# A change to a kernel

A Trainium2 kernel in Tile for eight cores. Each change is traced through the code before it is run; then its result is given, and at the end why.

## The inputs

From the reference program:

~~~python
D_MODEL = 1024
BATCH = 1
SEQ = 512
DEPTH = 1
HEAD_DIM = 64
A_Q_HEADS = 8
A_KV_HEADS = 2
A_GROUP = A_Q_HEADS // A_KV_HEADS
B_GROUPS = ((128, 1), (512, 4), (2048, 16))
B_HEADS_PER_GROUP = 4
B_HEADS = B_HEADS_PER_GROUP * len(B_GROUPS)
GRID_W = 64
ROPE_THETA = 10000.0
Q_BLOCK = 128
N_EXPERTS = 16
EXPERT_FF = 1024
EC_CAPACITY_FACTOR = 2
NORM_EPS = 1e-6
NEG_INF = -1e30
A_Q_W = A_Q_HEADS * HEAD_DIM
A_KV_W = A_KV_HEADS * HEAD_DIM
B_W = B_HEADS * HEAD_DIM
B_OUT_W = B_HEADS_PER_GROUP * HEAD_DIM
N_IN = A_Q_W + 2 * A_KV_W + 3 * B_W + 2 * D_MODEL
kernel_name = "hybrid_gqa2drope_dilated_alibi_ecmoe"
_drawn_inputs = setup_float32
def setup_float32(seed: int = 0) -> dict:
    key = jax.random.key(0)
    ks = jax.random.split(key, 16)
    f32 = jnp.float32
    nrm = lambda k, shape, fan_in: jax.random.normal(k, shape, f32) * (fan_in ** -0.5)
    gain = lambda k, shape: 1.0 + 0.02 * jax.random.normal(k, shape, f32)
    return {
        "x": jax.random.normal(ks[0], (BATCH, SEQ, D_MODEL), f32),
        "norm1_g": gain(ks[1], (DEPTH, D_MODEL)),
        "w_in": nrm(ks[2], (DEPTH, D_MODEL, N_IN), D_MODEL),
        "b_gates": 0.1 * jax.random.normal(ks[3], (DEPTH, 2 * D_MODEL), f32),
        "q_norm_g": gain(ks[4], (DEPTH, HEAD_DIM)),
        "k_norm_g": gain(ks[5], (DEPTH, HEAD_DIM)),
        "w_o_a": nrm(ks[6], (DEPTH, A_Q_W, D_MODEL), A_Q_W),
        "w_o_b": nrm(ks[7], (DEPTH, B_OUT_W, D_MODEL), B_OUT_W),
        "w_out": nrm(ks[8], (DEPTH, D_MODEL, D_MODEL), D_MODEL),
        "norm2_g": gain(ks[9], (DEPTH, D_MODEL)),
        "w_router": nrm(ks[10], (DEPTH, D_MODEL, N_EXPERTS), D_MODEL),
        "w_gate": nrm(ks[11], (DEPTH, N_EXPERTS, D_MODEL, EXPERT_FF), D_MODEL),
        "w_up": nrm(ks[12], (DEPTH, N_EXPERTS, D_MODEL, EXPERT_FF), D_MODEL),
        "w_down": nrm(ks[13], (DEPTH, N_EXPERTS, EXPERT_FF, D_MODEL), EXPERT_FF),
        "normf_g": gain(ks[14], (D_MODEL,)),
    }
def setup_float32(seed=0):
    import zlib
    import numpy as np
    out = dict(_drawn_inputs(seed))
    spreads = {}
    factors = {'norm1_g': 7.175,
     'b_gates': 7.675,
     'q_norm_g': 8.0,
     'k_norm_g': 8.0,
     'norm2_g': 3.278,
     'normf_g': 2.876}
    for name, (base, spread) in spreads.items():
        noise = np.random.default_rng([zlib.crc32(name.encode()), seed]).standard_normal(out[name].shape)
        drawn = base * np.exp(spread * noise) if base else spread * noise
        out[name] = __import__('jax').numpy.asarray(drawn.astype(out[name].dtype))
    for name, factor in factors.items():
        out[name] = (out[name] * factor).astype(out[name].dtype)
    return out
def setup_inputs():
    return {k: jnp.asarray(v).astype(jnp.bfloat16) for k, v in setup_float32(0).items()}
~~~

## The kernel

This version passes the check below.

~~~python
import numpy as np
import ml_dtypes
import concourse.bass as bass
from concourse import mybir
F32 = mybir.dt.float32
BF = mybir.dt.bfloat16
F16 = mybir.dt.float16
ALU = mybir.AluOpType
ACT = mybir.ActivationFunctionType
AX = mybir.AxisListType
G8 = [list(range(8))]
W8 = ("core_a", "core_b", "hbm")
EPS = 1e-6
NB = 928
def input_shard_spec():
    return {
        "w_o_a": (None, None, W8),
        "w_o_b": (None, None, W8),
        "w_gate": (None, W8, None, None),
        "w_up": (None, W8, None, None),
        "w_down": (None, W8, None, None),
    }
def _u_of():
    i = np.arange(4)[:, None]
    p = np.arange(128)[None, :]
    return 256 * (i >> 1) + 4 * (p & 63) + 2 * (i & 1) + (p >> 6)
def _tables():
    u = _u_of()
    bf = ml_dtypes.bfloat16
    dist = np.full((128, 2, NB), 1e30, np.float32)
    for i in range(2):
        q = u[i][:, None]
        col = 0
        for gi, tiles, n in ((1, (i, i + 2), 128), (2, (i, i + 2), 128), (0, (0, 1), 128), (0, (2, 3), 80)):
            dil = (1, 4, 16)[gi]
            for t in tiles:
                d = np.abs(q - u[t][None, :n])
                ok = (d % dil == 0) & (d <= 64 * dil)
                dist[:, i, col:col + n] = np.where(ok, d, 1e30)
                col += n
        assert col == NB
    assert (dist[:, 0, 0:512] == dist[:, 1, 0:512]).all()
    dist = np.concatenate([dist[:, 0, 0:512], dist[:, 0, 512:], dist[:, 1, 512:]], 1).astype(bf)
    slopes = np.exp2(-8.0 * np.arange(1, 13, dtype=np.float32) / 12).reshape(3, 4)
    eye = np.eye(128, dtype=np.float32)
    slp = np.zeros((4, 128, 3), np.float32)
    for j in range(4):
        for q, g in enumerate((1, 2, 0)):
            slp[j, :, q] = np.float32(-8.0) * slopes[g, j]
    rev = eye[::-1].copy()
    rope = np.zeros((2, 128, 2, 4, 64), np.float32)
    for s in range(2):
        t = (u if s == 0 else 511 - u).T
        inv = (1.0 / (10000.0 ** (np.arange(0, 32, 2, dtype=np.float32) / np.float32(32)))).astype(np.float32)
        ar = (t // 64).astype(np.float32)[:, :, None] * inv
        ac = (t % 64).astype(np.float32)[:, :, None] * inv
        rope[s, :, 0] = np.concatenate([np.cos(ar), np.cos(ar), np.cos(ac), np.cos(ac)], -1)
        rope[s, :, 1] = np.concatenate([-np.sin(ar), np.sin(ar), -np.sin(ac), np.sin(ac)], -1)
    permb = np.stack([eye, rev]).astype(bf)
    z = np.zeros_like(eye)
    perm16 = np.stack([np.concatenate([eye, eye, z], 1), np.concatenate([rev, z, rev], 1)]).astype(np.float16)
    tw = u.reshape(-1)
    L = np.where(tw[None, :] < tw[:, None], -1e-37, 0).astype(np.float32)
    L = L.reshape(4, 128, 512).transpose(1, 0, 2).astype(bf)
    m = np.arange(128)
    sel0 = (m[:, None] == m[None, :] % 64).astype(np.float32)
    sel1 = (m[:, None] == 64 + m[None, :] % 64).astype(np.float32)
    iota = np.broadcast_to(np.arange(64, dtype=np.float32)[None], (128, 64))
    esel = np.zeros((2, 258), np.float32)
    esel[0, 0:128] = 1
    esel[1, 128:256] = 1
    esel[0, 256] = 1
    esel[1, 257] = 1
    return dict(dist=dist, slp=slp, rope=rope, permb=permb, perm16=perm16, L=np.ascontiguousarray(L), esel=esel, identb=np.concatenate([eye, iota, sel0, sel1], 1).astype(bf))
def kernel(tc, ins, outs):
    nc = tc.nc
    T = {k: nc.inline_tensor(v, name="tab_" + k) for k, v in _tables().items()}
    x, w_in, out = ins["x"], ins["w_in"], outs[0]
    sync, act, dve, pool, pe = nc.sync, nc.scalar, nc.vector, nc.gpsimd, nc.tensor
    pid = sync.partition_id()
    s_, j_, kv_ = pid & 1, (pid >> 1) & 3, (pid >> 2) & 1
    pid_a = act.partition_id()
    sa_, kva_ = pid_a & 1, (pid_a >> 2) & 1
    cdyn = (pid >> 1) & 1
    ns_ = 1 - s_
    pperm = tc.sbuf_pool(name="perm", bufs=1)
    P0 = pperm.__enter__()
    ps_cm = tc.psum_pool(name="ps", bufs=1)
    PS = ps_cm.__enter__()
    def sm(name, dt=F32):
        return PS.tile([128, 512] if dt == F32 else [128, 1024], dt, name=name, tag="sm", bufs=8)
    def pe_warm(n):
        scratch = sm("scratch")
        for _ in range(n):
            pe.matmul(scratch[:], identb, Lt[:, 0, :], start=True, stop=True, skip_group_check=True)
    wg = P0.tile([128, 2, 8, 1024], BF, name="wg")
    wu0 = P0.tile([128, 8, 1024], BF, name="wu0")
    wo = P0.tile([128, 8, 1024], BF, name="wo")
    wu1 = P0.tile([128, 8, 1024], BF, name="wu1")
    c32 = P0.tile([128, 256], F32, name="c32")
    identi = P0.tile([128, 448], BF, name="identi")
    identb, iota = identi[:, 0:128], identi[:, 128:192]
    gcol = P0.tile([128, 16], F32, name="gcol")
    mhalf = P0.tile([128, 16], F32, name="mhalf")
    mixr = P0.tile([128, 8, 64], F16, name="mixr")
    mixT = P0.tile([128, 512], F16, name="mixT")
    xo = P0.tile([128, 512], BF, name="xo")
    g2b = P0.tile([128, 512], BF, name="g2b")
    gfb = P0.tile([128, 512], BF, name="gfb")
    wr = P0.tile([128, 8, 16], BF, name="wr")
    Lt = P0.tile([128, 4, 512], BF, name="Lt")
    esel = P0.tile([2, 258], F32, name="esel")
    wrg = P0.tile([128, 8, 16], F32, name="wrg")
    ident32, pairm, sel0, sel1 = (c32[:, 0:128], c32[:, 128:256], identi[:, 192:320], identi[:, 320:448])
    dve.memset(mhalf[:], -0.5)
    p1cm = tc.sbuf_pool(name="ph1", bufs=1)
    P1 = p1cm.__enter__()
    xr = P1.tile([128, 4, 1024], BF, name="xr")
    permb = P1.tile([128, 128], BF, name="permb")
    perm32 = P1.tile([128, 128], F32, name="perm32")
    perm16 = P1.tile([128, 384], F16, name="perm16")
    vecs = P1.tile([16, 128], BF, name="vecs")
    bgv = P1.tile([2, 128], BF, name="bgv")
    warm = P1.tile([128, 8], F32, name="warm")
    act.activation(warm[:], mhalf[:, 0:8], ACT.Exp)
    wraw = P1.tile([128, 8, 768], BF, name="wraw")
    wB = w_in[0, :, 768:3072].rearrange("(k p) (a j c) -> p k a j c", p=128, j=4, c=64)
    wA = w_in[0, :, 0:768].rearrange("(k p) (a c) -> p k a c", p=128, c=64)
    xv = x.rearrange("b (h n c e) d -> (b h) c e n d", h=2, n=64, c=2, e=2)
    act.dma_start(out=identi[:], in_=T["identb"][:, :])
    act.dma_start(out=permb[:], in_=T["permb"][bass.ds(sa_, 1), :, :].rearrange("a p f -> (a p) f"))
    pool.dma_start(out=vecs[0:8, :], in_=ins["norm1_g"][0].rearrange("(k p) -> k p", p=128))
    pool.dma_start(out=vecs[8:16, :], in_=ins["norm2_g"][0].rearrange("(k p) -> k p", p=128))
    bv = ins["b_gates"][0].rearrange("(g c f) -> g c f", g=2, c=8)
    def load_x(i):
        h = s_ if i < 2 else ns_
        c = s_ if i % 2 == 0 else ns_
        sync.dma_start(out=xr[:, i, :], in_=xv[bass.ds(h, 1), bass.ds(c, 1), :, :, :].rearrange("h c e n d -> (h c) e n d")[0])
    def load_wb(kk):
        sync.dma_start(out=wraw[:, kk, 128:704].rearrange("p (a c) -> p a c", c=64), in_=wB[:, kk, :, bass.ds(j_, 1), :].rearrange("p a j c -> p a (j c)"))
    def load_wa(q):
        ks = slice(4 * q, 4 * q + 4)
        for c0, blk in ((0, pid_a), (64, 8 + kva_), (704, 10 + kva_)):
            act.dma_start(out=wraw[:, ks, c0:c0 + 64], in_=wA[:, ks, bass.ds(blk, 1), :].rearrange("p k a c -> p k (a c)"))
    load_x(0)
    load_x(1)
    load_wa(0)
    load_x(2)
    load_x(3)
    for kk in range(8):
        load_wb(kk)
        if kk == 1:
            load_wa(1)
            act.dma_start(out=bgv[:], in_=bv[:, bass.ds(pid_a, 1), :].rearrange("g c f -> g (c f)"))
    rope = P1.tile([128, 2, 4, 64], F32, name="rope")
    sync.dma_start(out=rope[:], in_=T["rope"][bass.ds(s_, 1), :, :, :, :].rearrange("a p c t f -> (a p) c t f"))
    qkg = P1.tile([128, 2, 64], BF, name="qkg")
    pool.dma_start(out=qkg[:, 0, :], in_=ins["q_norm_g"][0:1, :].to_broadcast([128, 64]))
    pool.dma_start(out=qkg[:, 1, :], in_=ins["k_norm_g"][0:1, :].to_broadcast([128, 64]))
    sync.dma_start(out=perm16[:], in_=T["perm16"][bass.ds(s_, 1), :, :].rearrange("a p f -> (a p) f"))
    wgr = P1.tile([128, 8, 2, 128], BF, name="wgr")
    wGv = w_in[0, :, 3072:5120].rearrange("(k p) (g c f) -> p k g c f", p=128, g=2, c=8)
    for g in range(2):
        sync.dma_start(out=wgr[:, :, g, :], in_=wGv[:, :, g, bass.ds(pid, 1), :].rearrange("p k c f -> p k (c f)"))
    dist = P1.tile([128, 2 * NB - 512], BF, name="dist")
    sync.dma_start(out=dist[:], in_=T["dist"][:, :])
    slp = P1.tile([128, 3], F32, name="slp")
    sync.dma_start(out=slp[:], in_=T["slp"][bass.ds(j_, 1), :, :].rearrange("a p q -> (a p) q"))
    woa = P1.tile([64, 8, 128], BF, name="woa")
    wob = P1.tile([128, 4, 128], BF, name="wob")
    sync.dma_start(out=woa[:], in_=ins["w_o_a"][0].rearrange("(h p) f -> p h f", p=64))
    sync.dma_start(out=wob[64:128], in_=ins["w_o_b"][0].rearrange("(h p) f -> p h f", p=64))
    sync.dma_start(out=wr[:], in_=ins["w_router"][0].rearrange("(k p) e -> p k e", p=128))
    for h in range(2):
        xov = x.rearrange("b (h n c e) (s d) -> (b h) c e n s d", h=2, n=64, c=2, e=2, s=2)
        sync.dma_start(out=xo[64 * h:64 * h + 64, :], in_=xov[bass.ds(kv_, 1), bass.ds(cdyn, 1), bass.ds(s_, 1), :, h, :].rearrange("h c e n d -> (h c e) n d")[0])
        sync.dma_start(out=g2b[64 * h:64 * h + 64, :], in_=ins["norm2_g"][0:1, 512 * h:512 * h + 512].to_broadcast([64, 512]))
        sync.dma_start(out=gfb[64 * h:64 * h + 64, :], in_=ins["normf_g"].rearrange("(a d) -> a d", a=2)[h:h + 1, :].to_broadcast([64, 512]))
    sync.dma_start(out=esel[:], in_=T["esel"][:, :])
    sync.dma_start(out=Lt[:], in_=T["L"][:, :, :])
    wov = ins["w_out"][0].rearrange("(k p) f -> p k f", p=128)
    for q in range(4):
        sync.dma_start(out=wo[:, 2 * q:2 * q + 2, :], in_=wov[:, 2 * q:2 * q + 2, :])
    for dst, nm, e in ((wg[:, 0], "w_gate", 0), (wu0[:], "w_up", 0), (wg[:, 1], "w_gate", 1)):
        v = ins[nm][0, e].rearrange("(k p) f -> p k f", p=128)
        for q in range(4 if e == 0 else 1):
            sync.dma_start(out=dst[:, 2 * q:2 * q + 2, :], in_=v[:, 2 * q:2 * q + 2, :])
    ms = tc.manual_schedule(engines={mybir.EngineType.Activation, mybir.EngineType.DVE, mybir.EngineType.PE, mybir.EngineType.Pool})
    ms.__enter__()
    pool.tensor_copy(perm32[:], permb[:])
    vps = sm("vps", BF)
    pe.transpose(vps[:, 0:16], vecs[:, :], identi[0:16, 0:16])
    dve.tensor_copy(gcol[:, 0:16], vps[:, 0:16])
    xT = P1.tile([128, 4, 8, 128], BF, name="xT")
    ss = P1.tile([128, 4], F32, name="ss")
    sqs = P1.tile([128, 1024], BF, name="sqs")
    for i in range(4):
        tp = sm(f"xtp{i}", BF)
        for k in range(8):
            pe.transpose(tp[:, 128 * k:128 * k + 128], xr[:, i, 128 * k:128 * k + 128], permb[:])
        if i < 2:
            act.activation(sqs[:], xr[:, i, :], ACT.Square, accum_out=ss[:, i:i + 1])
        (act.copy if i == 3 else dve.tensor_copy)(xT[:, i].rearrange("p k f -> p (k f)"), tp[:])
    whi = P1.tile([128, 8, 768], F16, name="whi")
    wlo = P1.tile([128, 8, 512], BF, name="wlo")
    gw32 = P1.tile([128, 2, 512], F32, name="gw32")
    for k in range(8):
        dve.tensor_scalar(out=whi[:, k, :], in0=wraw[:, k, :], scalar1=gcol[:, k:k + 1], scalar2=None, op0=ALU.mult)
        if k % 2:
            gw = gw32[:, (k // 2) % 2, :]
            act.activation(gw, wraw[:, k, 0:512], ACT.Copy, scale=gcol[:, k:k + 1])
            pool.tensor_tensor(out=wlo[:, k, :], in0=gw, in1=whi[:, k, 0:512], op=ALU.subtract)
            if k < 4:
                i = 2 + k // 2
                act.activation(sqs[:], xr[:, i, :], ACT.Square, accum_out=ss[:, i:i + 1])
        else:
            dve.scalar_tensor_tensor(out=wlo[:, k, :], in0=wraw[:, k, 0:512], scalar=gcol[:, k:k + 1], in1=whi[:, k, 0:512], op0=ALU.mult, op1=ALU.subtract)
    zA_ = sm("zA")
    zB_ = [sm("zB0"), sm("zB1"), sm("zB23")]
    zv = [sm("zv01"), sm("zv23")]
    def zbv(i):
        return zB_[i][:, 0:384] if i < 2 else zB_[2][:, 256 * (i - 2):256 * (i - 2) + 192]
    def z_a(i, k):
        for w in (whi, wlo):
            pe.matmul(zA_[:, 128 * i:128 * i + 128], xT[:, i, k, :], w[:, k, 0:128], start=(k == 0 and i == 0 and w is whi), stop=(k == 7 and w is wlo), skip_group_check=True)
    def z_b(i, k):
        a = 128 if i < 2 else 320
        for w in (whi, wlo):
            pe.matmul(zbv(i), xT[:, i, k, :], w[:, k, a:512], start=(k == 0 and i < 3 and w is whi), stop=(k == 7 and w is wlo), skip_group_check=True)
    def z_v(i, k):
        pe.matmul(zv[i // 2][:, 256 * (i % 2):256 * (i % 2) + 256], xT[:, i, k, :], whi[:, k, 512:768], start=(k == 0 and i % 2 == 0), stop=(k == 7), skip_group_check=True)
    gq = P1.tile([128, 2, 64], F32, name="gq")
    gsw = P1.tile([128, 2, 64], F32, name="gsw")
    pool.tensor_scalar(out=gq[:, 0, :], in0=qkg[:, 0, :], scalar1=0.125, scalar2=None, op0=ALU.mult)
    pool.tensor_copy(gq[:, 1, :], qkg[:, 1, :])
    g4 = gq[:].rearrange("p a (h s f) -> p (a h) s f", h=2, s=2)
    gs4 = gsw[:].rearrange("p a (h s f) -> p (a h) s f", h=2, s=2)
    pool.tensor_copy(gs4[:, :, 0, :], g4[:, :, 1, :])
    pool.tensor_copy(gs4[:, :, 1, :], g4[:, :, 0, :])
    Cg = P1.tile([128, 4, 2, 64], F32, name="Cg")
    Sg = P1.tile([128, 4, 2, 64], F32, name="Sg")
    for a in range(2):
        pool.tensor_tensor(out=Cg[:, :, a, :], in0=rope[:, 0], in1=gq[:, a:a + 1, :].to_broadcast([128, 4, 64]), op=ALU.mult)
        pool.tensor_tensor(out=Sg[:, :, a, :], in0=rope[:, 1], in1=gsw[:, a:a + 1, :].to_broadcast([128, 4, 64]), op=ALU.mult)
    pool.tensor_copy(ident32, identb)
    pool.tensor_tensor(out=pairm, in0=sel0, in1=sel1, op=ALU.add)
    whg = P1.tile([128, 8, 256], F16, name="whg", tag="wraw")
    hlB = P1.tile([128, 4, 6, 2, 64], BF, name="hlB")
    vsb = P1.tile([128, 4, 256], F16, name="vsb")
    KT = P1.tile([128, 3, 512], BF, name="KT")
    QB = P1.tile([128, 2, 3, 2, 128], BF, name="QB")
    KQ = P1.tile([128, 4, 3, 128], BF, name="KQ")
    hlA = P1.tile([128, 4, 2, 2, 64], BF, name="hlA", tag="rope")
    def tdup(o_, ap):
        pe.transpose(o_[0:64], ap, identb)
        pe.transpose(o_[64:128], ap, identb)
    def evac_b(i):
        r = rstd[:, i:i + 1]
        a0 = 0 if i < 2 else 3
        zb = zbv(i).rearrange("p (a f) -> p a f", f=64)
        act.activation(hlB[:, i, a0:6, 0, :], zb, ACT.Copy, scale=r)
        dve.scalar_tensor_tensor(out=hlB[:, i, a0:6, 1, :], in0=zb, scalar=r, in1=hlB[:, i, a0:6, 0, :], op0=ALU.mult, op1=ALU.subtract)
    def evac_v(i):
        act.activation(vsb[:, i, :], zv[i // 2][:, 256 * (i % 2):256 * (i % 2) + 256], ACT.Copy, scale=rstd[:, i:i + 1])
    def transK(i):
        tp = sm(f"kt{i}", BF)
        for g in range(3):
            pe.transpose(tp[:, 128 * g:128 * g + 128], hlB[:, i, 3 + g].rearrange("p a f -> p (a f)"), identb)
        act.copy(KT[:, :, 128 * i:128 * i + 128], tp[:, 0:384].rearrange("p (a f) -> p a f", a=3))
    def transQ(i):
        tq = sm(f"qt{i}", BF)
        for g in range(3):
            for hl in range(2):
                m = g * 2 + hl
                tdup(tq[:, 128 * m:128 * m + 128], hlB[:, i, g, hl, :])
        dve.tensor_copy(QB[:, i].rearrange("p g h f -> p (g h f)"), tq[:, 0:768])
    sqA = P1.tile([128, 8, 64], F32, name="sqA")
    m12 = P1.tile([128, 2, 8, 64], F32, name="m12")
    m1, m2 = m12[:, 0], m12[:, 1]
    ra = P1.tile([128, 8, 64], F32, name="ra")
    rqt = [P1.tile([128, 8], F32, name=f"rq{n}") for n in range(4)]
    hlA8 = hlA[:].rearrange("p t a h f -> p (t a) h f")
    def rope_a():
        act.activation(sqA[:].rearrange("p a f -> p (a f)"), zA_[:], ACT.Square)
        dve.tensor_reduce(out=rqt[0][:], in_=sqA[:], axis=AX.X, op=ALU.add)
        dve.scalar_tensor_tensor(out=rqt[1][:].rearrange("p (t a) -> p t a", a=2), in0=rqt[0][:].rearrange("p (t a) -> p t a", a=2), scalar=1.0 / 64, in1=rvar[:].unsqueeze(2).to_broadcast([128, 4, 2]), op0=ALU.mult, op1=ALU.mult)
        dve.tensor_scalar(out=rqt[2][:], in0=rqt[1][:], scalar1=EPS, scalar2=None, op0=ALU.add)
        pool.tensor_tensor(out=rqt[3][:], in0=rqt[2][:], in1=mhalf[:, 0:8], op=ALU.pow)
        dve.tensor_tensor(out=m1.rearrange("p a f -> p (a f)"), in0=zA_[:], in1=Cg[:].rearrange("p t a f -> p (t a f)"), op=ALU.mult)
        z4 = zA_[:].rearrange("p (b s f) -> p b s f", s=2, f=16)
        m4 = m2.rearrange("p a (h s f) -> p (a h) s f", s=2, f=16)
        s4 = Sg[:].rearrange("p t a (h s f) -> p (t a h) s f", s=2, f=16)
        for q in range(2):
            dve.tensor_tensor(out=m4[:, :, q, :], in0=z4[:, :, 1 - q, :], in1=s4[:, :, q, :], op=ALU.mult)
        pool.tensor_tensor(out=m1, in0=m1, in1=m2, op=ALU.add)
    def rope_b():
        dve.tensor_tensor(out=rqt[0][:].rearrange("p (t a) -> p t a", a=2), in0=rqt[3][:].rearrange("p (t a) -> p t a", a=2), in1=rstd[:].unsqueeze(2).to_broadcast([128, 4, 2]), op=ALU.mult)
        for j in range(2):
            sl = slice(4 * j, 4 * j + 4)
            dve.tensor_tensor(out=ra[:, sl], in0=m1[:, sl], in1=rqt[0][:, sl].unsqueeze(2).to_broadcast([128, 4, 64]), op=ALU.mult)
            act.copy(hlA8[:, sl, 0, :], ra[:, sl])
            pool.tensor_tensor(out=hlA8[:, sl, 1, :], in0=ra[:, sl], in1=hlA8[:, sl, 0, :], op=ALU.subtract)
    def transA(i):
        tp = sm(f"ka{i}", BF)
        pe.transpose(tp[:, 0:128], hlA[:, i, 1].rearrange("p a f -> p (a f)"), identb)
        for hl in range(2):
            tdup(tp[:, 128 + 128 * hl:256 + 128 * hl], hlA[:, i, 0, hl, :])
        (act.copy if i < 2 else dve.tensor_copy)(KQ[:, i].rearrange("p a f -> p (a f)"), tp[:, 0:384])
    for k in range(4):
        for i in range(4):
            z_a(i, k)
            z_b(i, k)
            z_v(i, k)
    sps = sm("sps")
    pe.matmul(sps[:, 0:4], perm32[:], ss[:], start=True, stop=True)
    msq = P1.tile([128, 4], F32, name="msq")
    rstd = P1.tile([128, 4], F32, name="rstd")
    rvar = P1.tile([128, 4], F32, name="rvar")
    dve.tensor_scalar(out=msq[:], in0=sps[:, 0:4], scalar1=1.0 / 1024, scalar2=EPS, op0=ALU.mult, op1=ALU.add)
    pool.tensor_tensor(out=rstd[:], in0=msq[:], in1=mhalf[:, 0:4], op=ALU.pow)
    dve.tensor_tensor(out=rvar[:], in0=rstd[:], in1=rstd[:], op=ALU.mult)
    bps = sm("bps", BF)
    pe.transpose(bps[:, 0:2], bgv[:, :], identi[0:2, 0:2])
    hb = P1.tile([128, 2], F32, name="hb")
    dve.tensor_scalar(out=hb[:], in0=bps[:, 0:2], scalar1=0.5, scalar2=None, op0=ALU.mult)
    ex = P1.tile([128, 512], F16, name="ex")
    def p_exp(S, ncol, nm, scale, name):
        p = P1.tile([128, ncol], F16, name=name + "p", tag=f"p{ncol}", bufs=2)
        l = P1.tile([128, 1], F32, name=name + "l", tag="l", bufs=4)
        act.activation(p[:], S, ACT.Exp, bias=nm, scale=scale, accum_out=l[:])
        return p, l, name
    def p_norm(p, l, name):
        rl = P1.tile([128, 1], F32, name=name + "rl", tag="rl", bufs=4)
        dve.reciprocal(rl[:], l[:])
        dve.tensor_scalar(out=p[:], in0=p[:], scalar1=rl[:], scalar2=None, op0=ALU.mult)
    SB = {}
    def scoresB(i):
        SB[i] = [sm(f"SB{i}a"), sm(f"SB{i}b")]
        rg = {0: (KT[:, 1, :].rearrange("p (a b f) -> p a b f", a=2, b=2)[:, :, i, :], 1, 0, 256),
              1: (KT[:, 2, :].rearrange("p (a b f) -> p a b f", a=2, b=2)[:, :, i, :], 2, 256, 512),
              2: (KT[:, 0, 0:256], 0, 512, 768),
              3: (KT[:, 0, 256:512].rearrange("p (a f) -> p a f", a=2)[:, :, 0:80], 0, 768, NB)}
        for bank in range(2):
            S, o = SB[i][bank], 512 * bank
            for n, m in enumerate(((0, 1), (2, 3))[bank]):
                rhs, g, a, b = rg[m]
                for hl in range(2):
                    pe.matmul(S[:, a - o:b - o], QB[:, i, g, hl, :], rhs, start=(n == 0 and hl == 0), stop=(hl == 1), skip_group_check=True)
    SBB = {}
    def addB(i):
        Sb = SBB[i] = P1.tile([128, NB], F32, name=f"Sb{i}", tag="m12" if i else "Sb", bufs=1)
        for q, (a, b) in enumerate(((0, 256), (256, 512), (512, NB))):
            o = a if a < 512 else 512 + (NB - 512) * i
            dve.scalar_tensor_tensor(out=Sb[:, a:b], in0=dist[:, o:o + b - a], scalar=slp[:, q:q + 1], in1=SB[i][a // 512][:, a % 512:a % 512 + b - a], op0=ALU.mult, op1=ALU.add)
    def maxB(i):
        Sb = SBB[i]
        mx = P1.tile([128, 1], F32, name=f"mx{i}", tag="mx", bufs=2)
        nm = P1.tile([128, 1], F32, name=f"nm{i}", tag="nm", bufs=4)
        dve.tensor_reduce(out=mx[:], in_=Sb[:], axis=AX.X, op=ALU.max, negate=True)
        dve.tensor_scalar(out=nm[:], in0=mx[:], scalar1=0.125, scalar2=None, op0=ALU.mult)
        return p_exp(Sb[:], NB, nm[:], 0.125, f"B{i}")
    chunksB = [[(1, i, 0, 128), (1, i + 2, 128, 128), (2, i, 256, 128), (2, i + 2, 384, 128), (0, 0, 512, 128), (0, 1, 640, 128), (0, 2, 768, 80), (0, 3, 848, 80)] for i in range(2)]
    PTB, ptb = {}, {}
    def ptB_pe(i, p):
        PTB[i] = sm(f"PTB{i}", F16)
        for m, (g, t, col, n) in enumerate(chunksB[i]):
            pe.transpose(PTB[i][0:n, 128 * m:128 * m + 128], p[:, col:col + n], perm16[:, 0:128])
        ptb[i] = P1.tile([128, 1024], F16, name=f"ptB{i}", tag="pt", bufs=2)
        act.copy(ptb[i][0:80, 768:1024], PTB[i][0:80, 768:1024])
    def ptB_dve(i):
        dve.tensor_copy(ptb[i][:, 0:768], PTB[i][:, 0:768])
    def pvB(i, pt):
        for m, (g, t, col, n) in enumerate(chunksB[i]):
            pe.matmul(oAB[64:128, 128 * i:128 * i + 128], vsb[0:n, t, 64 * g:64 * g + 64], pt[0:n, 128 * m:128 * m + 128], start=(m == 0), stop=(m == 7), skip_group_check=True)
    SA = {}
    def scoresA(i):
        SA[i] = sm(f"SA{i}")
        for hl in range(2):
            pe.matmul(SA[i][:], KQ[:, i, 1 + hl, :], KQ[:, :, 0, :], start=(hl == 0), stop=(hl == 1))
    def maxA(i):
        nm = P1.tile([128, 1], F32, name=f"nmA{i}", tag="nm", bufs=4)
        dve.tensor_reduce(out=nm[:], in_=SA[i][:], axis=AX.X, op=ALU.max, negate=True)
        return p_exp(SA[i][:], 512, nm[:], 1.0, f"A{i}")
    def ptA(i, p):
        PT = sm(f"PTA{i}", F16)
        for m in range(4):
            pe.transpose(PT[:, 128 * m:128 * m + 128], p[:, 128 * m:128 * m + 128], perm16[:, 0:128])
        pt = P1.tile([128, 512], F16, name=f"ptA{i}", tag="pta", bufs=2)
        act.copy(pt[:], PT[:, 0:512])
        return pt
    def pvA(i, pt):
        for m in range(4):
            pe.matmul(oAA[0:64, 128 * i:128 * i + 128], vsb[:, m, 192:256], pt[:, 128 * m:128 * m + 128], start=(m == 0), stop=(m == 3), skip_group_check=True)
    zgs = P1.tile([128, 4, 256], F16, name="zgs", tag="sqs")
    ZG = {}
    def gate_z(i, part=None):
        if part != 1:
            ZG[i] = sm(f"zg{i}")
        for k in (range(8) if part is None else range(4 * part, 4 * part + 4)):
            pe.matmul(ZG[i][:, 0:256], xT[:, i, k, :], whg[:, k, :], start=(k == 0), stop=(k == 7), skip_group_check=True)
    def gate_e(i):
        act.activation(zgs[:, i, :], ZG[i][:, 0:256], ACT.Copy, scale=rstd[:, i:i + 1])
    def gate_t(g):
        gT = sm(f"gT{g}")
        for w in range(4):
            o_ = gT[:, 128 * w:128 * w + 128]
            pe.matmul(o_, zgs[:, w, 128 * g:128 * g + 128], perm16[:, 128:256], start=True, stop=False, skip_group_check=True)
            pe.matmul(o_, zgs[:, 3 - w, 128 * g:128 * g + 128], perm16[:, 256:384], start=False, stop=True, skip_group_check=True)
        act.activation(tg[g][:], gT[:], ACT.Tanh, bias=hb[:, g:g + 1], scale=0.5)
    tg = [P1.tile([128, 512], F32, name=f"tg{g}", tag=("xr", "sqA")[g]) for g in range(2)]
    for i in range(4):
        for k in range(4, 8):
            z_a(i, k)
    rope_a()
    for k in range(4, 8):
        act.activation(whg[:, k, :], wgr[:, k].rearrange("p g f -> p (g f)"), ACT.Copy, scale=gcol[:, k:k + 1])
    for i in (2, 3):
        for k in range(4, 8):
            z_b(i, k)
    evac_b(2)
    evac_b(3)
    for i in range(2):
        for k in range(4, 8):
            z_b(i, k)
        evac_b(i)
    transK(2)
    transK(3)
    transK(0)
    transQ(0)
    transK(1)
    rope_b()
    transQ(1)
    scoresB(0)
    for k in range(4, 8):
        z_v(0, k)
    for k in range(4):
        pool.tensor_scalar(out=whg[:, k, :], in0=wgr[:, k].rearrange("p g f -> p (g f)"), scalar1=gcol[:, k:k + 1], scalar2=None, op0=ALU.mult)
    pool.tensor_tensor(out=wrg[:], in0=wr[:], in1=gcol[:, 8:16].unsqueeze(2).to_broadcast([128, 8, 16]), op=ALU.mult)
    transA(0)
    transA(1)
    addB(0)
    B0 = maxB(0)
    transA(2)
    transA(3)
    scoresB(1)
    addB(1)
    p_norm(*B0)
    for i in range(1, 4):
        for k in range(4, 8):
            z_v(i, k)
    for i in range(4):
        evac_v(i)
    scoresA(0)
    oAB = sm("oAB")
    ptB_pe(0, B0[0])
    B1 = maxB(1)
    ptB_dve(0)
    scoresA(1)
    gate_z(0, 0)
    A0 = maxA(0)
    pvB(0, ptb[0])
    gate_z(0, 1)
    p_norm(*B1)
    A1 = maxA(1)
    ptB_pe(1, B1[0])
    scoresA(2)
    p_norm(*A0)
    ptB_dve(1)
    gate_z(1, 0)
    t0 = ptA(0, A0[0])
    pvB(1, ptb[1])
    act.copy(ex[64:128, 0:256], oAB[64:128, 0:256])
    A2 = maxA(2)
    oAA = sm("oAA")
    scoresA(3)
    def load_late(dst, nm, e, qs, ready):
        v = ins[nm][0, e].rearrange("(k p) f -> p k f", p=128)
        for q in qs:
            pool.tensor_copy(dst[0:2, 2 * q:2 * q + 2, 0:1], ready)
            sync.dma_start(out=dst[:, 2 * q:2 * q + 2, :], in_=v[:, 2 * q:2 * q + 2, :])
    oall = [P1.tile([128, 8, 256], F16, name=f"oall{q}", tag=("gw32", "wgr")[q]) for q in range(2)]
    with tc.collective(replica_groups=G8, shared_outs=[t[:] for t in oall], sems=3) as cc:
        inB = cc.remote_dma_broadcast_einops(oall[0][64:128], ex[64:128, 0:256], remote_sem=cc.sems[0], repeat="R p f -> S p R f")
        p_norm(*A1)
        pvA(0, t0)
        t1 = ptA(1, A1[0])
        gate_z(1, 1)
        A3 = maxA(3)
        p_norm(*A2)
        pvA(1, t1)
        dve.tensor_copy(ex[0:64, 0:256], oAA[0:64, 0:256])
        inA = [cc.remote_dma_broadcast_einops(oall[0][0:64], ex[0:64, 0:256], remote_sem=cc.sems[1], repeat="R p f -> S p R f")]
        gate_e(0)
        gate_z(2, 0)
        t2 = ptA(2, A2[0])
        gate_e(1)
        p_norm(*A3)
        pvA(2, t2)
        t3 = ptA(3, A3[0])
        gate_z(2, 1)
        pvA(3, t3)
        dve.tensor_copy(ex[0:64, 256:512], oAA[0:64, 256:512])
        inA.append(cc.remote_dma_broadcast_einops(oall[1][0:64], ex[0:64, 256:512], remote_sem=cc.sems[2], repeat="R p f -> S p R f"))
        load_late(wg[:, 1], "w_gate", 1, range(1, 4), ex[0:2, 256:258].unsqueeze(2))
        gate_e(2)
        gate_z(3)
        gate_e(3)
        cc.wait_inc(cc.sems[0], inB, acquire=[oall[0][64:128]])
        gate_t(1)
        gate_t(0)
        for j in range(2):
            cc.wait_inc(cc.sems[1 + j], inA[j], acquire=[oall[j][0:64]])
    ya = [sm(f"ya{q}") for q in range(2)]
    yb = sm("yb")
    for r in range(8):
        if r % 2 == 0:
            pe.matmul(yb[:, 0:256], wob[64:128, r // 2, :], oall[0][64:128, r, :], start=(r == 0), stop=(r == 6), skip_group_check=True)
        else:
            for q in range(2):
                pe.matmul(yb[:, 128 * (3 - q):128 * (3 - q) + 128], wob[64:128, r // 2, :], oall[0][64:128, r, 128 * q:128 * q + 128], start=False, stop=(r == 7), skip_group_check=True)
    first = [True, True]
    for j in range(2):
        for r in (0, 2, 4, 6, 1, 3, 5, 7) if j == 0 else (1, 3, 5, 7, 0, 2, 4, 6):
            if r % 2 == 0:
                pe.matmul(ya[j][:, 0:256], woa[:, r, :], oall[j][0:64, r, :], start=first[j], stop=(j == 1 and r == 6), skip_group_check=True)
                first[j] = False
            else:
                for q in range(2):
                    pe.matmul(ya[1 - j][:, 128 * (1 - q):128 * (1 - q) + 128], woa[:, r, :], oall[j][0:64, r, 128 * q:128 * q + 128], start=first[1 - j], stop=(j == 1 and r == 7), skip_group_check=True)
                    first[1 - j] = False
    pe_warm(7)
    mab = P1.tile([128, 2, 512], F32, name="mab", tag="wlo")
    mb, ma = mab[:, 0, :], mab[:, 1, :]
    dve.scalar_tensor_tensor(out=mb, in0=tg[1][:], scalar=1.0, in1=yb[:], op0=ALU.add, op1=ALU.mult)
    for q in range(2):
        c = slice(256 * q, 256 * q + 256)
        dve.scalar_tensor_tensor(out=ma[:, c], in0=tg[0][:, c], scalar=1.0, in1=ya[q][:, 0:256], op0=ALU.add, op1=ALU.mult)
        dve.tensor_tensor(out=mixT[:, c], in0=ma[:, c], in1=mb[:, c], op=ALU.add)
    with tc.collective(replica_groups=G8, shared_outs=[mixr[:]], sems=1) as cc:
        inc = cc.remote_dma_broadcast_einops(mixr[:], mixT[:], remote_sem=cc.sems[0], rearrange="R p (S f) -> S p R f")
        load_late(wu1, "w_up", 1, range(4), mixT[0:2, 510:512].unsqueeze(2))
        cc.wait_inc(cc.sems[0], inc, acquire=[mixr[:]])
    p1cm.__exit__(None, None, None)
    p2cm = tc.sbuf_pool(name="ph2", bufs=1)
    P2 = p2cm.__enter__()
    wd = P2.tile([128, 2, 8, 1024], BF, name="wd")
    ain = P2.tile([2, 8, 64], F32, name="ain")
    h2all = P2.tile([128, 8, 512], BF, name="h2all")
    cc_cm = tc.collective(replica_groups=G8, shared_outs=[ain[:], h2all[:]], sems=2)
    cc = cc_cm.__enter__()
    xps = [sm(f"xps{c}") for c in range(2)]
    x1 = P2.tile([128, 512], F32, name="x1")
    n2s = P2.tile([128, 2], F32, name="n2s")
    n2scr = P2.tile([128, 512], BF, name="n2scr")
    xtp = [sm(f"x1tp{c}") for c in range(2)]
    x1T = P2.tile([128, 512], F32, name="x1T")
    for c in range(2):
        cs = slice(256 * c, 256 * c + 256)
        for k in range(8):
            for h in range(2):
                pe.matmul(xps[c][64 * h:64 * h + 64, 0:256], mixr[:, k, :], wo[:, k, 512 * h + 256 * c:512 * h + 256 * c + 256], start=(k == 0), stop=(k == 7), skip_group_check=True)
        dve.scalar_tensor_tensor(out=x1[:, cs], in0=xps[c][:, 0:256], scalar=0.5, in1=xo[:, cs], op0=ALU.mult, op1=ALU.add)
        act.activation(n2scr[:, cs], x1[:, cs], ACT.Square, accum_out=n2s[:, c:c + 1])
    for c in range(2):
        for b in range(2):
            pe.transpose(xtp[c][:, 128 * b:128 * b + 128], x1[:, 256 * c + 128 * b:256 * c + 128 * b + 128], ident32)
        dve.tensor_copy(x1T[:, 256 * c:256 * c + 256], xtp[c][:, 0:256])
    def row_rstd_tail(pp, name):
        s2 = P2.tile([128, 1], F32, name=name + "s2")
        dve.tensor_scalar(out=s2[:], in0=pp[:, 0:1], scalar1=1.0 / 1024, scalar2=EPS, op0=ALU.mult, op1=ALU.add)
        s3 = P2.tile([128, 1], F32, name=name + "s3")
        pool.tensor_tensor(out=s3[:], in0=s2[:], in1=mhalf[:, 0:1], op=ALU.pow)
        return s3
    pp2 = sm("n2ps")
    for c in range(2):
        pe.matmul(pp2[:, 0:1], pairm, n2s[:, c:c + 1], start=(c == 0), stop=(c == 1))
    r2 = row_rstd_tail(pp2, "n2")
    lps = sm("lps")
    for n, (c, h) in enumerate(((0, 0), (0, 1), (1, 0), (1, 1), (2, 0), (2, 1), (3, 0), (3, 1))):
        k = 4 * h + c
        pe.matmul(lps[0:64, 0:16], x1T[:, 128 * c + 64 * h:128 * c + 64 * h + 64], wrg[:, k, :], start=(n == 0), stop=(n == 7))
    lg = P2.tile([64, 16], F32, name="lg")
    dve.tensor_scalar(out=lg[:], in0=lps[0:64, 0:16], scalar1=r2[0:64], scalar2=None, op0=ALU.mult)
    nml = P2.tile([64, 1], F32, name="nml")
    dve.tensor_reduce(out=nml[:], in_=lg[:], axis=AX.X, op=ALU.max, negate=True)
    le = P2.tile([64, 16], F32, name="le")
    lsum = P2.tile([64, 1], F32, name="lsum")
    act.activation(le[:], lg[:], ACT.Exp, bias=nml[:], accum_out=lsum[:])
    h2 = P2.tile([128, 512], BF, name="h2")
    lrec = P2.tile([64, 1], F32, name="lrec")
    aff = P2.tile([64, 16], F32, name="aff")
    dve.scalar_tensor_tensor(out=h2[:], in0=x1[:], scalar=r2[:], in1=g2b[:], op0=ALU.mult, op1=ALU.mult)
    dve.reciprocal(lrec[:], lsum[:])
    dve.tensor_scalar(out=aff[:], in0=le[:], scalar1=lrec[:], scalar2=None, op0=ALU.mult)
    pe_warm(4)
    aps = sm("aps")
    pe.transpose(aps[0:16, 0:64], aff[:], c32[0:64, 0:64])
    affT = P2.tile([16, 64], F32, name="affT")
    dve.tensor_copy(affT[:], aps[0:16, 0:64])
    QW = ((0, 192), (192, 384), (384, 512))
    rsum = [sm("rsum0"), sm("rsum1")]
    def rs(q):
        a, b = QW[q]
        return rsum[0][:, a:b] if q < 2 else rsum[1][:, 0:b - a]
    for n, (a, b) in enumerate(((0, 384), (384, 512))):
        pe.matmul(rsum[n][:, 0:b - a], ident32, x1[:, a:b], start=True, stop=False, skip_group_check=True)
    pe_warm(2)
    inc0 = cc.remote_dma_broadcast_einops(ain[:], affT[:], remote_sem=cc.sems[0], rearrange="R (S e) f -> S e R f")
    inc1 = cc.remote_dma_broadcast_einops(h2all[:], h2[:], remote_sem=cc.sems[1], repeat="R p f -> S p R f")
    for e in range(2):
        load_late(wd[:, e], "w_down", e, range(4), h2[0:2, 0:2].unsqueeze(2))
    cc.wait_inc(cc.sems[0], inc0, acquire=[ain[:]])
    cc.wait_inc(cc.sems[1], inc1, acquire=[h2all[:]])
    cc_cm.__exit__(None, None, None)
    ar = ain[:].rearrange("e r f -> e (r f)")
    abs_ = [sm(f"ab{e}") for e in range(2)]
    acp = sm("acp")
    pe.matmul(abs_[0][:], esel[:, 0:128], ar, start=True, stop=True)
    for a in range(4):
        pe.transpose(acp[:, 2 * a:2 * a + 2], ar[:, 128 * a:128 * a + 128], c32[0:2, 0:2])
    acol = P2.tile([128, 8], F32, name="acol")
    dve.tensor_copy(acol[:], acp[:, 0:8])
    pe.matmul(abs_[1][:], esel[:, 128:256], ar, start=True, stop=True)
    rk = P2.tile([128, 2, 4], F32, name="rk")
    rkb = P2.tile([128, 2, 4], BF, name="rkb")
    xin = P2.tile([128, 2, 8, 64], BF, name="xin")
    actT = P2.tile([128, 2, 8, 64], BF, name="actT")
    Pn = P2.tile([128, 4, 2, 64], BF, name="Pn")
    rkd = P2.tile([128, 2, 8], BF, name="rkd")
    Pd = P2.tile([128, 2, 8, 64], BF, name="Pd")
    RP, AU = {}, {}
    def count(e, a):
        sc = P2.tile([128, 512], BF, name=f"sc{e}{a}", tag="sc2", bufs=2)
        dve.scalar_tensor_tensor(out=sc[:], in0=abs_[e][:], scalar=acol[:, 2 * a + e:2 * a + e + 1], in1=Lt[:, a, :], op0=ALU.subtract, op1=ALU.is_gt, accum_out=rk[:, e, a:a + 1])
    def fold_v(e):
        dve.tensor_scalar(out=rkb[:, e, :], in0=rk[:, e, :], scalar1=64.0, scalar2=None, op0=ALU.min)
    def fold_p(e):
        RP[e] = sm(f"rps{e}")
        for b, sl in enumerate((sel0, sel1)):
            pe.matmul(RP[e][:, 4 * b:4 * b + 4], sl, rkb[:, e, :], start=True, stop=True, skip_group_check=True)
    def fold(e):
        fold_v(e)
        fold_p(e)
    def onehot(e):
        dve.tensor_copy(rkd[:, e].rearrange("p (a b) -> p a b", b=2), RP[e][:, 0:8].rearrange("p (b a) -> p a b", b=2))
        dve.tensor_tensor(out=Pd[:, e], in0=iota.unsqueeze(1).to_broadcast([128, 8, 64]), in1=rkd[:, e].unsqueeze(2).to_broadcast([128, 8, 64]), op=ALU.is_equal)
    def gather(e):
        xg = [sm(f"xg{e}{h}") for h in range(2)]
        for c in range(4):
            for r in range(8):
                for h in range(2):
                    pe.matmul(xg[h][:, 64 * c:64 * c + 64], h2all[64 * h:64 * h + 64, r, 128 * c:128 * c + 128],
                              Pd[64 * h:64 * h + 64, e, r, :], start=(r == 0), stop=(r == 7), skip_group_check=True)
        for h in range(2):
            (act.copy if h else dve.tensor_copy)(xin[:, e, 4 * h:4 * h + 4, :].rearrange("p c f -> p (c f)"), xg[h][:, 0:256])
    def ffn(e, hf, mat):
        w = (wg[:, e], (wu0, wu1)[e])[mat]
        AU[e, hf, mat] = sm(f"au{e}{hf}{mat}")
        for f in range(4 * hf, 4 * hf + 4):
            for k in range(8):
                pe.matmul(AU[e, hf, mat][:, 64 * (f % 4):64 * (f % 4) + 64], w[:, k, 128 * f:128 * f + 128], xin[:, e, k, :], start=(k == 0), stop=(k == 7), skip_group_check=True)
    def silu(e, hf):
        a_, u_ = AU[e, hf, 0][:, 0:256], AU[e, hf, 1][:, 0:256]
        th = P2.tile([128, 256], F32, name=f"th{e}{hf}", tag="th", bufs=2)
        act.activation(th[:], a_, ACT.Tanh, scale=0.5)
        ta = P2.tile([128, 256], F32, name=f"ta{e}{hf}", tag="ta", bufs=2)
        dve.scalar_tensor_tensor(out=ta[:], in0=th[:], scalar=1.0, in1=a_, op0=ALU.add, op1=ALU.mult)
        dve.tensor_tensor(out=actT[:, e, 4 * hf:4 * hf + 4, :].rearrange("p f s -> p (f s)"), in0=ta[:], in1=u_, op=ALU.mult)
    def onehot_n(e):
        dve.tensor_tensor(out=Pn[:, :, e, :], in0=iota.unsqueeze(1).to_broadcast([128, 4, 64]), in1=rkb[:, e, :].unsqueeze(2).to_broadcast([128, 4, 64]), op=ALU.is_equal)
    pe_warm(6)
    for a in range(4):
        count(0, a)
    fold(0)
    pe_warm(4)
    count(1, 0)
    onehot(0)
    count(1, 1)
    count(1, 2)
    gather(0)
    ffn(0, 0, 0)
    count(1, 3)
    fold_v(1)
    ffn(0, 0, 1)
    fold_p(1)
    onehot(1)
    ffn(0, 1, 0)
    silu(0, 0)
    gather(1)
    ffn(0, 1, 1)
    onehot_n(0)
    onehot_n(1)
    ffn(1, 0, 0)
    silu(0, 1)
    ffn(1, 0, 1)
    ahl = P2.tile([128, 4, 2, 2], BF, name="ahl")
    ac3 = acol[:].rearrange("p (a e) -> p a e", e=2)
    dve.tensor_copy(ahl[:, :, 0, :], ac3)
    dve.tensor_tensor(out=ahl[:, :, 1, :], in0=ac3, in1=ahl[:, :, 0, :], op=ALU.subtract)
    gps = sm("gps")
    for a in range(4):
        pe.matmul(gps[:, 0:4], Pn[:, a].rearrange("p e f -> p (e f)"), ahl[:, a].rearrange("p h e -> p (h e)"), start=(a == 0), stop=(a == 3))
    g4_ = P2.tile([128, 4], F32, name="g4")
    dve.tensor_copy(g4_[:], gps[:, 0:4])
    gs = P2.tile([128, 1], F32, name="gs")
    for e in range(2):
        q = slice(64 * e, 64 * e + 64)
        dve.tensor_tensor(out=gs[q, :], in0=g4_[q, e:e + 1], in1=g4_[q, 2 + e:3 + e], op=ALU.add)
    ghalf = P2.tile([128, 1], F32, name="ghalf")
    dve.tensor_scalar(out=ghalf[:], in0=gs[:], scalar1=0.5, scalar2=None, op0=ALU.mult)
    stp = sm("stp", BF)
    for a in range(4):
        pe.transpose(stp[:, 128 * a:128 * a + 128], Pn[:, a].rearrange("p e f -> p (e f)"), identb)
    PscT = P2.tile([128, 512], BF, name="PscT")
    dve.tensor_copy(PscT[:], stp[:, 0:512])
    silu(1, 0)
    ffn(1, 1, 0)
    ffn(1, 1, 1)
    silu(1, 1)
    y = P2.tile([128, 2, 512], BF, name="y")
    crecv = [P2.tile([128, 8, b - a], BF, name=f"crecv{q}") for q, (a, b) in enumerate(QW)]
    with tc.collective(replica_groups=G8, shared_outs=[t[:] for t in crecv], sems=3) as cc:
        incs = []
        YP = {}
        def down(q, h):
            a, b = QW[q]
            YP[q, h] = sm(f"yps{q}{h}")
            for f in range(8):
                for e in range(2):
                    pe.matmul(YP[q, h][64 * e:64 * e + 64, 0:b - a], actT[:, e, f, :], wd[:, e, f, 512 * h + a:512 * h + b], start=(f == 0), stop=(f == 7), skip_group_check=True)
            if h:
                dve.tensor_scalar(out=y[:, h, a:b], in0=YP[q, h][:, 0:b - a], scalar1=ghalf[:], scalar2=None, op0=ALU.mult)
            else:
                act.activation(y[:, h, a:b], YP[q, h][:, 0:b - a], ACT.Copy, scale=ghalf[:])
        def scatter(q):
            a, b = QW[q]
            w = b - a
            nd = 512 // w
            csend = P2.tile([128, 8, w], BF, name=f"csend{q}")
            for m, s in enumerate(range(0, 8, nd)):
                cp = sm(f"cp{q}{s}")
                for d in range(nd):
                    for h in range(2):
                        pe.matmul(cp[64 * h:64 * h + 64, w * d:w * d + w], PscT[:, 64 * (s + d):64 * (s + d) + 64], y[:, h, a:b], start=True, stop=True, skip_group_check=True)
                (act.copy if m % 2 else dve.tensor_copy)(csend[:, s:s + nd, :].rearrange("p s f -> p (s f)"), cp[:, 0:nd * w])
            incs.append(cc.remote_dma_broadcast_einops(crecv[q][:], csend[:], remote_sem=cc.sems[q], rearrange="R p S f -> S p R f"))
        down(0, 0)
        down(0, 1)
        down(1, 0)
        scatter(0)
        down(1, 1)
        down(2, 0)
        scatter(1)
        down(2, 1)
        scatter(2)
        pe_warm(2)
        for q in range(3):
            cc.wait_inc(cc.sems[q], incs[q], acquire=[crecv[q][:]])
    fs1 = P2.tile([128, 2], F32, name="fs1")
    fscr = P2.tile([128, 512], BF, name="fscr")
    for q in range(3):
        for r in range(8):
            pe.matmul(rs(q), identb, crecv[q][:, r, :], start=False, stop=(r == 7 and q > 0), skip_group_check=True)
        if q:
            act.activation(fscr[:, 0:384] if q == 1 else fscr[:, 384:512], rsum[q - 1][:, 0:(384, 128)[q - 1]], ACT.Square, accum_out=fs1[:, q - 1:q])
    pp = sm("nfps")
    for q in range(2):
        pe.matmul(pp[:, 0:1], pairm, fs1[:, q:q + 1], start=(q == 0), stop=(q == 1))
    rf = row_rstd_tail(pp, "nf")
    fo = P2.tile([128, 2, 256], BF, name="fo")
    fin = [P2.tile([128, 8, 256], BF, name=f"fin{q}") for q in range(2)]
    with tc.collective(replica_groups=G8, shared_outs=[t[:] for t in fin], sems=2) as cc:
        incs = []
        for q in range(2):
            for n, a, b in (((0, 0, 256),), ((0, 256, 384), (1, 384, 512)))[q]:
                dve.scalar_tensor_tensor(out=fo[:, q, a - 256 * q:b - 256 * q], in0=rsum[n][:, a - 384 * n:b - 384 * n], scalar=rf[:], in1=gfb[:, a:b], op0=ALU.mult, op1=ALU.mult)
            incs.append(cc.remote_dma_broadcast_einops(fin[q][:], fo[:, q, :], remote_sem=cc.sems[q], repeat="R p f -> S p R f"))
        for q in range(2):
            cc.wait_inc(cc.sems[q], incs[q], acquire=[fin[q][:]])
    ov = out.rearrange("b (h n g) (s q f) -> (b h) s q n g f", h=2, g=4, s=2, q=2)
    engs = iter((sync, act, pool, sync, act, pool, sync, act))
    for q in range(2):
        for g in range(2):
            for h in range(2):
                next(engs).dma_start(out=ov[g, h, q], in_=fin[q][64 * h:64 * h + 64, 4 * g:4 * g + 4, :])
    ms.__exit__(None, None, None)
    p2cm.__exit__(None, None, None)
    ps_cm.__exit__(None, None, None)
    pperm.__exit__(None, None, None)
~~~

## The check

Each version is built for the chip and then run in the instruction-level simulator with its race detector on. The run must end, and the outputs must be finite and agree with the reference within bounds. A version can fail by a data race, a semaphore race, a deadlock, NaN or inf, wrong values, a read of memory that it has not written, or a refusal by the build. The simulator fills memory that was never written with NaN and refuses most reads of bytes that still belong to an earlier tile. Tile gives a tile its slot at its first write; tiles of one tag take their slots in the order in which the code first writes them, while other ready work may be reordered; a deadlock over slots is found when the kernel is built.

## Change 1, to the kernel above

~~~diff
--- before.py
+++ after.py
@@ -244,6 +244,7 @@
         pool.tensor_tensor(out=Sg[:, :, a, :], in0=rope[:, 1], in1=gsw[:, a:a + 1, :].to_broadcast([128, 4, 64]), op=ALU.mult)
     pool.tensor_copy(ident32, identb)
     pool.tensor_tensor(out=pairm, in0=sel0, in1=sel1, op=ALU.add)
+    pool.tensor_scalar(out=pairm, in0=pairm, scalar1=1.0 / 1024, scalar2=None, op0=ALU.mult)
     whg = P1.tile([128, 8, 256], F16, name="whg", tag="wraw")
     hlB = P1.tile([128, 4, 6, 2, 64], BF, name="hlB")
     vsb = P1.tile([128, 4, 256], F16, name="vsb")
@@ -494,16 +495,17 @@
         gate_z(2, 0)
         t2 = ptA(2, A2[0])
         gate_e(1)
+        gate_z(2, 1)
         p_norm(*A3)
         pvA(2, t2)
         t3 = ptA(3, A3[0])
-        gate_z(2, 1)
+        gate_z(3, 0)
         pvA(3, t3)
         dve.tensor_copy(ex[0:64, 256:512], oAA[0:64, 256:512])
         inA.append(cc.remote_dma_broadcast_einops(oall[1][0:64], ex[0:64, 256:512], remote_sem=cc.sems[2], repeat="R p f -> S p R f"))
         load_late(wg[:, 1], "w_gate", 1, range(1, 4), ex[0:2, 256:258].unsqueeze(2))
         gate_e(2)
-        gate_z(3)
+        gate_z(3, 1)
         gate_e(3)
         cc.wait_inc(cc.sems[0], inB, acquire=[oall[0][64:128]])
         gate_t(1)
@@ -529,13 +531,13 @@
                     pe.matmul(ya[1 - j][:, 128 * (1 - q):128 * (1 - q) + 128], woa[:, r, :], oall[j][0:64, r, 128 * q:128 * q + 128], start=first[1 - j], stop=(j == 1 and r == 7), skip_group_check=True)
                     first[1 - j] = False
     pe_warm(7)
-    mab = P1.tile([128, 2, 512], F32, name="mab", tag="wlo")
-    mb, ma = mab[:, 0, :], mab[:, 1, :]
-    dve.scalar_tensor_tensor(out=mb, in0=tg[1][:], scalar=1.0, in1=yb[:], op0=ALU.add, op1=ALU.mult)
+    mb = P1.tile([128, 512], F32, name="mb", tag="wlo")
+    ma = [P1.tile([128, 256], F32, name=f"ma{q}", tag=("Sb", "m12")[q]) for q in range(2)]
+    dve.scalar_tensor_tensor(out=mb[:], in0=tg[1][:], scalar=1.0, in1=yb[:], op0=ALU.add, op1=ALU.mult)
     for q in range(2):
         c = slice(256 * q, 256 * q + 256)
-        dve.scalar_tensor_tensor(out=ma[:, c], in0=tg[0][:, c], scalar=1.0, in1=ya[q][:, 0:256], op0=ALU.add, op1=ALU.mult)
-        dve.tensor_tensor(out=mixT[:, c], in0=ma[:, c], in1=mb[:, c], op=ALU.add)
+        dve.scalar_tensor_tensor(out=ma[q][:], in0=tg[0][:, c], scalar=1.0, in1=ya[q][:, 0:256], op0=ALU.add, op1=ALU.mult)
+        (dve if q else pool).tensor_tensor(out=mixT[:, c], in0=ma[q][:], in1=mb[:, c], op=ALU.add)
     with tc.collective(replica_groups=G8, shared_outs=[mixr[:]], sems=1) as cc:
         inc = cc.remote_dma_broadcast_einops(mixr[:], mixT[:], remote_sem=cc.sems[0], rearrange="R p (S f) -> S p R f")
         load_late(wu1, "w_up", 1, range(4), mixT[0:2, 510:512].unsqueeze(2))
@@ -566,10 +568,8 @@
             pe.transpose(xtp[c][:, 128 * b:128 * b + 128], x1[:, 256 * c + 128 * b:256 * c + 128 * b + 128], ident32)
         dve.tensor_copy(x1T[:, 256 * c:256 * c + 256], xtp[c][:, 0:256])
     def row_rstd_tail(pp, name):
-        s2 = P2.tile([128, 1], F32, name=name + "s2")
-        dve.tensor_scalar(out=s2[:], in0=pp[:, 0:1], scalar1=1.0 / 1024, scalar2=EPS, op0=ALU.mult, op1=ALU.add)
         s3 = P2.tile([128, 1], F32, name=name + "s3")
-        pool.tensor_tensor(out=s3[:], in0=s2[:], in1=mhalf[:, 0:1], op=ALU.pow)
+        pool.tensor_scalar(out=s3[:], in0=pp[:, 0:1], scalar1=EPS, scalar2=-0.5, op0=ALU.add, op1=ALU.pow)
         return s3
     pp2 = sm("n2ps")
     for c in range(2):
@@ -615,9 +615,9 @@
     ar = ain[:].rearrange("e r f -> e (r f)")
     abs_ = [sm(f"ab{e}") for e in range(2)]
     acp = sm("acp")
-    pe.matmul(abs_[0][:], esel[:, 0:128], ar, start=True, stop=True)
     for a in range(4):
         pe.transpose(acp[:, 2 * a:2 * a + 2], ar[:, 128 * a:128 * a + 128], c32[0:2, 0:2])
+    pe.matmul(abs_[0][:], esel[:, 0:128], ar, start=True, stop=True)
     acol = P2.tile([128, 8], F32, name="acol")
     dve.tensor_copy(acol[:], acp[:, 0:8])
     pe.matmul(abs_[1][:], esel[:, 128:256], ar, start=True, stop=True)
@@ -668,13 +668,13 @@
         dve.tensor_tensor(out=actT[:, e, 4 * hf:4 * hf + 4, :].rearrange("p f s -> p (f s)"), in0=ta[:], in1=u_, op=ALU.mult)
     def onehot_n(e):
         dve.tensor_tensor(out=Pn[:, :, e, :], in0=iota.unsqueeze(1).to_broadcast([128, 4, 64]), in1=rkb[:, e, :].unsqueeze(2).to_broadcast([128, 4, 64]), op=ALU.is_equal)
-    pe_warm(6)
+    pe_warm(5)
     for a in range(4):
         count(0, a)
     fold(0)
-    pe_warm(4)
+    pe_warm(2)
+    onehot(0)
     count(1, 0)
-    onehot(0)
     count(1, 1)
     count(1, 2)
     gather(0)
~~~

### Trace

1. The hunks, in order.
   - Prologue: a new `pool.tensor_scalar` scales `pairm` (columns 128:256 of `c32`, SBUF F32) in place by 1/1024.
   - Gate section: `gate_z(2, 1)` moves ahead of `p_norm(*A3)`. `gate_z(3)` splits into `gate_z(3, 0)` before `pvA(3, t3)` and `gate_z(3, 1)` in the old place. This touches PSUM tiles `zg2` and `zg3`, tag `sm`.
   - Mix: `mab` becomes `mb` (tag `wlo`) and `ma[0]`, `ma[1]` (tags `Sb`, `m12`). The q=0 add goes to `pool`.
   - `row_rstd_tail`: `s2` and its DVE instruction go away. One `pool.tensor_scalar` reads `pp[:, 0:1]` and does add then pow.
   - `ar`: the `acp` transposes now precede the `ab0` matmul.
   - Routing: `pe_warm` counts go 6 to 5 and 4 to 2, and `onehot(0)` moves ahead of `count(1, 0)`.

2. `pairm` scaling. Is it ordered after its producer, and who else reads the matrix? The line before writes `pairm` on the same engine: `pool.tensor_tensor(out=pairm, in0=sel0, in1=sel1, op=ALU.add)`. The new line reads and writes the same partitions, so each Q7 core reads what that core wrote, and Tile tracks the read-after-write. All operands are in SBUF. The only readers are the matmuls `pe.matmul(pp2[:, 0:1], pairm, ...)` and `pe.matmul(pp[:, 0:1], pairm, ...)`, both much later. The factor 1/1024 is a power of two, so the scaled entries 0 and 2^-10 are exact, and the removed `scalar1=1.0 / 1024` moves here once for both uses. This closes on values.

3. Gate reordering, slots. Does the order of first writes in tag `sm` change into a cycle? Old order near here: `PTA1`, `zg2`, `PTA2`, `PTA3`, `zg3`, `gT1`, `gT0`. New order: `gate_z(2, 0)` first-writes `zg2`, then `PTA2`; `gate_z(2, 1)` writes the existing tile because `part != 1` is false; `PTA3`; then `gate_z(3, 0)` creates `zg3`. The order is the same. When `zg3` needs a slot, the tiles still open are `oAA`, `zg2` and perhaps `PTA3`. `SA3` is finished by `A3`, and `zg0` and `zg1` by `gate_e(0)` and `gate_e(1)`, all printed earlier. Eight slots suffice and nothing waits on a later instruction.

4. Gate reordering, accumulation. Each half covers `range(4 * part, 4 * part + 4)`: k=0..3, with `start=True` at k=0, then k=4..7 with `stop` at 7. Between the halves for `zg3` only `pvA(3)` runs on the tensor engine, into `oAA`, another tile and so another bank. Can its `start` clear the bits of `zg3`? The Trainium skill's PSUM page limits that clearing to the bank of the output, so no. `gate_e(2)` and `gate_e(3)` still follow the k=7 matmuls.

5. Mix tags. Do the new tiles fit, and are the former owners done? `Sb` holds 928 F32 = 3712 bytes, and `m12` holds max(4096, 3712) = 4096 bytes. `ma[q]` needs 1024 bytes in each. `mb` needs 2048 bytes in `wlo`, which holds 8192. Under `Sb` the order is `Sb0`, `ma0`; under `m12` it is `m12`, `Sb1`, `ma1`. The last reader of `Sb0` and `Sb1` is the Exp in `maxB`, which does not depend on the mix. `wlo` is last read in `z_b`. No slot waits on a later reader.

6. Mix values. For q=0, `pool` reads `ma[0][:]` and `mb[:, 0:256]`, both SBUF, and writes `mixT[:, 0:256]`. The PSUM operands `yb` and `ya[q]` remain inputs of DVE instructions only. For q=1, DVE writes columns 256:512. The broadcast reads all of `mixT`, so it depends on both writers. This is legal.

7. `row_rstd_tail`. Where does the new operand live? The call is `row_rstd_tail(pp2, "n2")` with `pp2 = sm("n2ps")`. `sm` returns `PS.tile(...)`, and `PS` comes from `tc.psum_pool(name="ps", bufs=1)`. The matmuls with `pairm` write it, which also places it in PSUM. The new line is `pool.tensor_scalar(out=s3[:], in0=pp[:, 0:1], scalar1=EPS, scalar2=-0.5, op0=ALU.add, op1=ALU.pow)`, and `pool` is `nc.gpsimd`. So a GpSimd instruction reads PSUM directly.
   The Trainium skill's page on PSUM states that GpSimd has no PSUM read or write port and that such an operand fails the compiler back end's verifier. The removed DVE instruction was what carried `pp[:, 0:1]` into the SBUF tile `s2`; the former Pool instruction read only `s2` and `mhalf`. The engine is named explicitly, so no choice of engine by the scheduler can rescue it. The second call, `row_rstd_tail(pp, "nf")` with `pp = sm("nfps")`, repeats the fault.

8. Arithmetic of that line, were it legal: sum/1024 + EPS, then power -0.5, which equals the former result. The fault is operand placement, not value.

9. `acp` first. Does swapping the tensor work create a hazard? `acp` and `ab0` are separate tiles, both fed by `ar` after the waits on `ain`. With `rsum0`, `rsum1`, `acp`, `ab0` and `ab1` live, five of eight slots are taken. `acol` is copied after all four transposes. Closed.

10. `onehot(0)` earlier. It reads `RP[0]`, written by `fold_p(0)` inside `fold(0)`, and `iota`. `fold_p` depends on `rkb[:, 0]`, from the four `count(0, a)` on DVE, all earlier. `count(1, 0)` then waits behind `onehot(0)` on DVE, while PE needs nothing from `count(1, 0)` to run `fold_p(0)`. No cycle. The shorter `pe_warm` runs only write `scratch`, which nothing reads.

11. Weighing. Steps 2 to 6, 9 and 10 close. Step 7 does not: a GpSimd instruction with a PSUM input is present on every schedule and is illegal as an operand, so it is met while the kernel is built, before any simulated run. The forecast is a refusal by the build at the `tensor_scalar` in `row_rstd_tail`.

Verdict before the run: the build refuses it (chance of passing: 3 in 100).

### Result

The version was refused by the build.

~~~text
AssertionError: tensor_scalar on nc.gpsimd: op0=add and op1=pow must each be one of bypass, add, subtract, mult, max, min, is_equal, is_gt, is_ge, is_le, is_lt, the Pool engine's TENSOR_SCALAR op set (neuron-cc: NCC_IXCG966 "Instruction engine check failed (Pool)"; a bit-vector op pair is a Vector-engine-only form there, NCC_IBIR766). not_equal and the bit-vector ops run on nc.vector.tensor_scalar; divide, pow, mod and abs_max on neither engine's tensor_scalar
~~~

## Trying a fix

The message names `tensor_scalar` on `nc.gpsimd` with `op0=add`, `op1=pow`; its list for Pool has `add` but no `pow`, and it adds that `pow` runs on neither engine's `tensor_scalar`. The change's line for `s3` in `row_rstd_tail` is the only printed one with that pair; the other Pool `tensor_scalar` lines use `mult`. Both calls, `n2` and `nf`, share it. Step 7 found another fault on the line, its PSUM input `pp[:, 0:1]`, which the message does not mention. Moving the line to DVE would cure only that one. A repair can bring the sum into SBUF with EPS added, then use the Pool `tensor_tensor` power that the passing kernel has. The factor 1/1024 stays in `pairm`, so the DVE line must not repeat it.

~~~diff
--- before.py
+++ after.py
@@ -570,5 +570,7 @@
     def row_rstd_tail(pp, name):
         s3 = P2.tile([128, 1], F32, name=name + "s3")
-        pool.tensor_scalar(out=s3[:], in0=pp[:, 0:1], scalar1=EPS, scalar2=-0.5, op0=ALU.add, op1=ALU.pow)
+        s2 = P2.tile([128, 1], F32, name=name + "s2")
+        dve.tensor_scalar(out=s2[:], in0=pp[:, 0:1], scalar1=EPS, scalar2=None, op0=ALU.add)
+        pool.tensor_tensor(out=s3[:], in0=s2[:], in1=mhalf[:, 0:1], op=ALU.pow)
         return s3
     pp2 = sm("n2ps")
~~~

DVE reads `pp` and adds EPS into `s2`; Pool raises `s2` to `mhalf`, both in SBUF, with a form that already passed. The scaled `pairm` gives sum/1024, so the result matches the former one. The two 4-byte `s2` tiles existed in the passing kernel, so no space is added. The remaining risk is a fault in the moved gate, mix or routing lines that the refusal hid; the slot order recounts without a cycle. Chance of passing: 90 in 100.

The patched version passed the check.

The run confirms that the build takes the DVE read into `s2` with the Pool power in `tensor_tensor`, and that the outputs agree; the patched version was not run on a chip. The patch cures the fault in both calls. It gives up the single-instruction tail: a DVE instruction and the `s2` tile return, while the scaling of `pairm` stays. Whether the build would have refused the PSUM input by itself was not run.

## Why change 1 failed

The deciding rule comes from the build's own message: `op0` and `op1` of a Pool `tensor_scalar` must each be in Pool's set for that instruction, and `pow` is on neither engine's `tensor_scalar`. `add` is in Pool's set, so `op1=ALU.pow` alone is what the message refuses; the same operation is taken in the Pool `tensor_tensor`. Before the change the power was a Pool `tensor_tensor` with `mhalf` as exponent, and a DVE instruction did the PSUM read.

On a chip. The build refuses this version, so no program exists and nothing reaches a chip.

The trace in hindsight. The forecast of a refusal at this line was right, but by another cause than the reported one: step 7 blamed the PSUM operand. That objection rests on a skill page; whether the build would have raised it once `pow` was corrected is not run. The patched version has neither fault, so its pass does not separate the two; it is the message that names `pow`.

Step 8 is false: "The fault is operand placement, not value" passes over `op1=ALU.pow`. The patched version keeps the `pairm`, gate, mix, `acp`, `pe_warm` and `onehot(0)` edits, so its pass supports what steps 2 to 6, 9 and 10 conclude, as far as the check goes.

To carry over. When an operation is moved into another instruction form or to another engine, check it against that instruction's own list on that engine, since `pow` accepted in one form may be refused in the other. For a Pool instruction, check also that no operand is in PSUM.
